# A change to a kernel

A Trainium2 kernel in Tile. Each change is traced through the code before it is run; then its result is given, and at the end why.

## The inputs

From the reference program:

~~~python
D_MODEL = 1024
BATCH = 1
SEQ = 128
DEPTH = 2
DEC_BATCH = 1
DEC_SEQ = 1024
PAST_LEN = 128
GRID_W = 64
EPS = 1e-6
D_CONV = 512
CONV_K = 31
NA_HEADS = 8
HEAD_DIM = 64
D_ATT = NA_HEADS * HEAD_DIM
NA_ROWS = 8
NA_COLS = 16
NA_QCB = 16
NA_KCB = NA_QCB + NA_COLS
ATT_SCALE = HEAD_DIM ** -0.5
Q_BLOCK = 128
D_IN_EVEN = 3 * D_CONV + 4 * D_ATT
SPLITS_EVEN = (D_CONV, 2 * D_CONV, 3 * D_CONV, 3 * D_CONV + D_ATT, 3 * D_CONV + 2 * D_ATT, 3 * D_CONV + 3 * D_ATT)
D_POOL = D_MODEL
POOL_WINDOWS = (2, 4, 8, 16)
POOL_GROUPS = 4
POOL_GD = D_POOL // POOL_GROUPS
kernel_name = 'hybrid_conv_natten_pool_diffusion_step'
_drawn_inputs = setup_inputs
def setup_inputs(seed: int = 0) -> dict:
    key = jax.random.key(seed)
    ks = jax.random.split(key, 32)
    def nrm(k, shape, s):
        return jax.random.normal(k, shape, jnp.float32) * s
    d = D_MODEL
    return {
        'x_prompt': nrm(ks[0], (BATCH, SEQ, d), 1.0),
        'x_sample': nrm(ks[1], (DEC_BATCH, DEC_SEQ, d), 1.0),
        'cache_k_0': nrm(ks[2], (DEC_BATCH, PAST_LEN, NA_HEADS, HEAD_DIM), 1.0),
        'cache_v_0': nrm(ks[3], (DEC_BATCH, PAST_LEN, NA_HEADS, HEAD_DIM), 1.0),
        'c': nrm(ks[4], (DEC_BATCH, d), 1.0),
        'c_ctx': nrm(ks[5], (d,), 1.0),
        'norm_g_0': 1.0 + nrm(ks[6], (d,), 0.02),
        'w_ada_0': nrm(ks[7], (d, 3 * d), 0.5 * d ** -0.5),
        'b_ada_0': nrm(ks[8], (3 * d,), 0.02),
        'w_in_0': nrm(ks[9], (d, D_IN_EVEN), d ** -0.5),
        'conv_w_0': nrm(ks[10], (CONV_K, D_CONV), CONV_K ** -0.5),
        'conv_b_0': nrm(ks[11], (D_CONV,), 0.01),
        'conv_ln_g_0': 1.0 + nrm(ks[12], (D_CONV,), 0.02),
        'conv_ln_b_0': nrm(ks[13], (D_CONV,), 0.01),
        'q_norm_0': 1.0 + nrm(ks[14], (HEAD_DIM,), 0.02),
        'k_norm_0': 1.0 + nrm(ks[15], (HEAD_DIM,), 0.02),
        'rpb_0': nrm(ks[16], (NA_HEADS, 2 * NA_ROWS - 1, 2 * NA_COLS - 1), 0.1),
        'w_out_0': nrm(ks[17], (D_CONV + D_ATT, d), (D_CONV + D_ATT) ** -0.5),
        'norm_g_1': 1.0 + nrm(ks[18], (d,), 0.02),
        'w_ada_1': nrm(ks[19], (d, 3 * d), 0.5 * d ** -0.5),
        'b_ada_1': nrm(ks[20], (3 * d,), 0.02),
        'w_in_1': nrm(ks[21], (d, 2 * D_POOL), d ** -0.5),
        'pool_w_1': nrm(ks[22], (POOL_GROUPS, POOL_GD, POOL_GD), POOL_GD ** -0.5),
        'pool_scale_1': 1.0 + nrm(ks[23], (D_POOL,), 0.02),
        'w_out_1': nrm(ks[24], (D_POOL, d), D_POOL ** -0.5),
    }
def setup_inputs(seed=0):
    import zlib
    import numpy as np
    out = dict(_drawn_inputs(seed))
    spreads = {}
    factors = {'cache_k_0': 7.048,
     'cache_v_0': 5.5,
     'norm_g_0': 2.836,
     'conv_b_0': 8.0,
     'conv_ln_g_0': 8.0,
     'conv_ln_b_0': 38.186,
     'q_norm_0': 8.0,
     'k_norm_0': 3.024,
     'rpb_0': 200.0,
     'norm_g_1': 8.0,
     'b_ada_1': 4.28,
     'pool_scale_1': 68.002}
    for name, (base, spread) in spreads.items():
        noise = np.random.default_rng([zlib.crc32(name.encode()), seed]).standard_normal(out[name].shape)
        drawn = base * np.exp(spread * noise) if base else spread * noise
        out[name] = jnp.asarray(drawn.astype(out[name].dtype))
    for name, factor in factors.items():
        out[name] = (out[name] * factor).astype(out[name].dtype)
    return out
~~~

## The kernel

This version passes the check below. Parts that the changes do not touch are left out, as marked.

~~~python
from collections import deque
from contextlib import ExitStack
import numpy as np
import concourse.bass as bass
import concourse.tile as tile
from concourse import mybir
from concourse.masks import make_identity
F32 = mybir.dt.float32
F32R = mybir.dt.float32r
AF = mybir.ActivationFunctionType
ALU = mybir.AluOpType
AX = mybir.AxisListType
P = 128
EPS = 1e-6
NEG = -1e30
D = 1024
G = 384
SLOT = 1536
WUNIT = 1024
V_C, V_CC, V_NG, V_BA, V_CB, V_LG, V_LB, V_PS, V_QN, V_KN = 0, 8, (16, 48), (24, 56), 80, 84, 88, 92, 100, 101
CB = (0, 8, 24, 32)
JT = (0, 1, 1, 2)
RS = ((0, 0, 0, 0, 0, 1, 2, 3), (4, 5, 6, 7, 8, 8, 8, 8))
DR0 = ((7, 6, 5, 4, 3, 3, 3, 3), (3, 3, 3, 3, 3, 2, 1, 0))
def body(tc, A, O):
    nc = tc.nc
    with ExitStack() as ctx:
        const = ctx.enter_context(tc.tile_pool(name="const", bufs=1))
        wp = ctx.enter_context(tc.tile_pool(name="wp", bufs=2))
        arena = ctx.enter_context(tc.tile_pool(name="arena", bufs=1))
        tmpp = ctx.enter_context(tc.tile_pool(name="tmpp", bufs=5))
        smp = ctx.enter_context(tc.tile_pool(name="smp", bufs=8))
        psp = ctx.enter_context(tc.tile_pool(name="psp", bufs=1, space=bass.MemoryType.PSUM))
        _body(tc, nc, A, O, const, wp, arena, tmpp, smp, psp)
def _body(tc, nc, A, O, const, wp, arena, tmpp, smp, psp):
    ve, se, gp, te, sy = nc.vector, nc.scalar, nc.gpsimd, nc.tensor, nc.sync
    uid = [0]
    def nm(s):
        uid[0] += 1
        return f"{s}_{uid[0]}"
    def slot(i, dtype=F32, name="s"):
        return arena.tile([P, SLOT], dtype, tag=f"S{i}", bufs=1, name=nm(name))
    def bank(tag):
        return psp.tile([P, 512], F32, tag=tag, bufs={"mm": 4, "tp": 2, "cv": 2}[tag], name=nm(tag))
    def tmp(name="t"):
        return tmpp.tile([P, 512], F32, tag="t", name=nm(name))
    def small(n=16, name="sm"):
        t = smp.tile([P, 16], F32, tag="sm", name=nm(name))
        return t[:, :n]
    def gr_tile(dtype=F32):
        return const.tile([P, 2048], dtype, tag="gr", name=nm("gr"))
    gr = gr_tile()
    def gtile(i):
        return gr[:, i * 512 : (i + 1) * 512]
    def f(ap):
        return ap.bitcast(F32)
    ident = const.tile([P, P], F32, name="ident")
    make_identity(nc, ident)
    mhalf = const.tile([P, 16], F32, name="mhalf")
    gp.memset(mhalf, -0.5)
    corr = {}
    for w in (2, 4, 8, 16):
        t = const.tile([P, w], F32, name=f"corr{w}")
        for i in range(w // 2):
            gp.memset(t[:, i : i + 1], float(w) / (w // 2 + i))
        for i in range(w // 2 - 1):
            gp.memset(t[:, w // 2 + i : w // 2 + i + 1], float(w) / (w - 1 - i))
        corr[w] = t
    rows = tmp("rows")
    for r0, src, n in (
        (V_C, A["c"][0], 8), (V_CC, A["c_ctx"], 8), (V_NG[0], A["norm_g_0"], 8), (V_BA[0], A["b_ada_0"], 24),
    ):
        (se if r0 == V_CC else sy).dma_start(rows[r0 : r0 + n, :P], src.rearrange("(r p) -> r p", p=P))
    XS = (12, 13, 14, 15, 17, 19, 20, 12, 13)
    def x_src(t):
        return A["x_prompt"][0] if t == 8 else A["x_sample"][0, t * P : (t + 1) * P, :]
    xt = {}
    def load_x(t):
        xt[t] = slot(XS[t], name="x")[:, :D]
        last["x"] = sy.dma_start(xt[t], x_src(t)).ins
    def rstd_of(ss, n, scale, width=1):
        r = small(width, "rstd")
        gp.tensor_scalar(r, ss, scale, EPS, ALU.mult, ALU.add)
        gp.tensor_tensor(r, r, mhalf[:, :width], ALU.pow)
        return r
    normal = set()
    def norm_x(t):
        if t in normal:
            return
        normal.add(t)
        if t not in xt:
            load_x(t)
        ss = small(1, "ss")
        se.activation(slot(18, name="junk")[:, :D], xt[t], AF.Square, accum_out=ss)
        r = rstd_of(ss, D, 1.0 / D)
        ve.tensor_scalar(xt[t], xt[t], r, None, ALU.mult)
    last = {}
    for t in range(3):
        load_x(t)
    NV, NV0 = 102, 48
    V = const.tile([P, NV], F32, name="V")
    vps = bank("tp")
    te.transpose(out=vps[:, :NV0], in_=rows[:NV0, :P], identity=ident[:NV0, :NV0])
    ve.tensor_copy(V[:, :NV0], vps[:, :NV0])
    th0 = small(16, "thc")
    se.activation(th0, V[:, :16], AF.Tanh, scale=0.5)
    cu = small(16, "cu")
    ve.scalar_tensor_tensor(cu, th0, 1.0, V[:, :16], ALU.add, ALU.mult)
    sc = const.tile([P, 8, 2], F32, name="sc")
    ve.tensor_scalar(sc.rearrange("p k c -> p c k"), cu.rearrange("p (c k) -> p c k", c=2), 0.5, None, ALU.mult)
    vq = const.tile([P, 12], F32, name="vq")
    qn8, lgh, lbh = vq[:, 0:1], vq[:, 1:5], vq[:, 5:9]
    kn = V[:, V_KN : V_KN + 1]
    convw = const.tile([P, 4, 32], F32, name="convw")
    rows2, cwn = tmp("rows2"), tmp("cwn")
    knb = const.tile([P, 64], F32, name="knb")
    late = [
        (rows2[r0 - NV0 : r0 - NV0 + n, :P], src.rearrange("(r p) -> r p", p=P))
        for r0, src, n in (
            (V_CB, A["conv_b_0"], 4), (V_NG[1], A["norm_g_1"], 8), (V_BA[1], A["b_ada_1"], 24),
            (V_LG, A["conv_ln_g_0"], 4), (V_LB, A["conv_ln_b_0"], 4), (V_PS, A["pool_scale_1"], 8),
        )
    ]
    for r0, src in ((V_QN, A["q_norm_0"]), (V_KN, A["k_norm_0"])):
        late.append((
            rows2[r0 - NV0 : r0 - NV0 + 1, :P].rearrange("o (a d) -> o a d", a=2),
            src.unsqueeze(0).unsqueeze(0).broadcast_to([1, 2, 64]),
        ))
    late.append((knb, A["k_norm_0"].unsqueeze(0).broadcast_to([P, 64])))
    late.append((cwn[:31, :], A["conv_w_0"]))
    def late_vectors():
        ps = bank("tp")
        te.transpose(out=ps[:, : NV - NV0], in_=rows2[: NV - NV0, :P], identity=ident[: NV - NV0, : NV - NV0])
        ve.tensor_copy(V[:, NV0:], ps[:, : NV - NV0])
        ve.tensor_scalar(qn8, V[:, V_QN : V_QN + 1], 0.125, None, ALU.mult)
        ve.tensor_scalar(lgh, V[:, V_LG : V_LG + 4], 0.5, None, ALU.mult)
        ve.tensor_scalar(lbh, V[:, V_LB : V_LB + 4], 0.5, None, ALU.mult)
        ps = bank("tp")
        for c in range(4):
            te.transpose(out=ps[:, c * 32 : c * 32 + 31], in_=cwn[:31, c * P : (c + 1) * P], identity=ident[:31, :31])
        ve.tensor_scalar(convw[:, :, :31], ps[:, :P].rearrange("p (c k) -> p c k", c=4)[:, :, :31], 0.5, None, ALU.mult)
    def split(raw, n=WUNIT, c=256):
        hi = wp.tile([P, WUNIT], F32R, tag="whi", bufs=4, name=nm("whi"))
        lo = wp.tile([P, WUNIT], F32R, tag="wlo", bufs=4, name=nm("wlo"))
        se.copy(hi[:, :n], raw[:, :n])
        ve.tensor_tensor(lo[:, :n], raw[:, :n], f(hi[:, :n]), ALU.subtract)
        return hi.rearrange("p (k c) -> p k c", c=c), lo.rearrange("p (k c) -> p k c", c=c)
    def load_raw0(c, u):
        wi = A["w_in_0"]
        mem = slot((18, 20)[c], name="raw")[:, :WUNIT] if u else None
        return load_raw([wi[:, c * P : (c + 1) * P], wi[:, 512 + c * P : 512 + (c + 1) * P]], (4 * u,), mem)[0]
    def load_raw(srcs, at=None, mem=None):
        raws = []
        if srcs and srcs[0].shape[1] == 512:
            for k0 in range(0, srcs[0].shape[0] // P, 2):
                raw = wp.tile([P, WUNIT], F32, tag="raw", bufs=2, name=nm("raw"))
# ... lines 157 to 160 left out
        for k0 in at or range(0, nk, 4):
            n = min(4, nk - k0)
            raw = mem if mem is not None else wp.tile([P, WUNIT], F32, tag="raw", bufs=2, name=nm("raw"))
# ... lines 164 to 172 left out
        return raws
    def wsl(units, part, k, c0, n):
        return units[k // 4][part][:, k % 4, c0 : c0 + n]
    def hsl(hs, part, k, g, a=0, n=G):
        return hs[g][k // 4][part][:, k % 4, a : a + n]
    def chain_ws(out, units, c0, hs, g, nk=8, ks=None):
        for k in ks or range(nk):
            for i, (a, b) in enumerate(((0, 0), (0, 1), (1, 0))):
                te.matmul(out, wsl(units, a, k, c0, P), hsl(hs, b, k, g), start=(k == 0 and i == 0), stop=(k == nk - 1 and i == 2))
    def chain_tok(out, units, hs, t):
        g, a = t // 3, (t % 3) * P
        for k in range(8):
            for i, (p, q) in enumerate(((0, 0), (0, 1), (1, 0))):
                te.matmul(out, hsl(hs, p, k, g, a, P), wsl(units, q, k, 0, 256), start=(k == 0 and i == 0), stop=(k == 7 and i == 2))
    streams, owed = [], [0.0]
    def bg(ns):
        owed[0] += ns
        i = 0
        while owed[0] > 0 and i < len(streams):
            v = next(streams[i], 0)
            if v == 0:
                del streams[i]
            elif v is None:
                i += 1
            else:
                owed[0] -= v
        owed[0] = min(owed[0], 0.0)
    def bg_until(cond):
        while streams and not cond():
            if next(streams[0], 0) == 0:
                del streams[0]
    def dma_later(dst, src):
        with tc.issue_after(last["x"]):
            last["d"] = sy.dma_start(dst, src)
    SH = [const.tile([P, 8, 2], F32, name=f"SH{l}") for l in range(2)]
    SC = [const.tile([P, 8, 2], F32, name=f"SC{l}") for l in range(2)]
    gsc = [tc.dram_tile([2, D], F32, name=f"gsc{l}") for l in range(2)]
    def fin_shift(l, dst, src, k0, n):
        b = V[:, V_BA[l] + k0 : V_BA[l] + k0 + n].unsqueeze(2).broadcast_to([P, n, 2])
        ve.tensor_tensor(dst[:, k0 : k0 + n, :], src, b, ALU.add)
    def fin_scale(l, dst, src, k0, n):
        b = V[:, V_BA[l] + 8 + k0 : V_BA[l] + 8 + k0 + n].unsqueeze(2).broadcast_to([P, n, 2])
        g = V[:, V_NG[l] + k0 : V_NG[l] + k0 + n].unsqueeze(2).broadcast_to([P, n, 2])
        ve.tensor_tensor(dst[:, k0 : k0 + n, :], src, b, ALU.add)
        ve.scalar_tensor_tensor(dst[:, k0 : k0 + n, :], dst[:, k0 : k0 + n, :], 1.0, g, ALU.add, ALU.mult)
    WAS = (0, 1, 4, 5, 2, 3, 6, 7, 8, 9, 10, 11, 16, 21, 22, 23)
    ads = [const.tile([P, P], F32, name=f"ads{i}") for i in range(2)]
    for t in ads:
        gp.memset(t, 0.0)
    for t in range(3):
        norm_x(t)
    first_w, wt = {}, {}
    def load_wada(m):
        for kh in range(2):
            for x in range(2):
                t = slot(WAS[4 * m + 2 * kh + x], name="wada")[:, :D].rearrange("p (k c) -> p k c", c=256)
                c0 = x * D + m * 256
                sy.dma_start(t, A["w_ada_0"][kh * 512 : (kh + 1) * 512, c0 : c0 + 256].rearrange("(k p) c -> p k c", p=P))
                wt[m, kh, x] = t
                if m and late:
                    sy.dma_start(*late.pop(0))
    def load_w0(c, u):
        first_w[c, u] = split(*load_raw0(c, u))
    load_wada(0)
    load_w0(0, 0)
    for t in range(3, 6):
        load_x(t)
    load_w0(1, 0)
    load_wada(1)
    load_wada(2)
    load_w0(0, 1)
    load_w0(1, 1)
    load_wada(3)
    adb = {}
    def ada0_rows(m):
        b = adb[m] = bank("tp")
        for k in range(8):
            for x in range(2):
                for q in range(2):
                    r = 32 * (2 * x + q)
                    te.matmul(
                        b[r : r + 2, :P], sc[:, k, :], wt[m, k // 4, x][:, k % 4, q * P : (q + 1) * P],
                        start=(k == 0), stop=(k == 7), tile_position=(0, r),
                    )
        t = ads[m % 2]
        for r in range(0, P, 32):
            ve.tensor_copy(t[r : r + 2, :], b[r : r + 2, :P])
    def ada0_cols(m):
        adt = adb[m][:, P : 2 * P]
        te.transpose(out=adt[:, :98], in_=ads[m % 2][:98, :], identity=ident[:98, :98])
        av = adt.rearrange("p (x q c) -> p x q c", x=2, q=2)
        fin_shift(0, SH[0], av[:, 0, :, 0:2], 2 * m, 2)
        fin_scale(0, SC[0], av[:, 1, :, 0:2], 2 * m, 2)
    ADS = (14, 15, 17, 16, 12, 13)
    adq = deque()
    def ada_strips(l, col, n, fin):
        st = {}
        def step(k):
            w = slot(ADS[st_i[0] % len(ADS)], name="wad")[:, : 4 * n]
            st_i[0] += 1
            dma_later(w, A[f"w_ada_{l}"][k * P : (k + 1) * P, col : col + 4 * n])
            if k == 0:
                st["b"] = bank("tp")
            for q in range(4):
                r = 32 * q
                te.matmul(
                    st["b"][r : r + 2, :n], sc[:, k, :], w[:, q * n : (q + 1) * n],
                    start=(k == 0), stop=(k == 7), tile_position=(0, r),
                )
            if k == 7:
                fin(st["b"])
        for k in range(8):
            adq.append(lambda k=k: step(k))
    st_i = [0]
    def ada_steps(n=None):
        while adq and n != 0:
            adq.popleft()()
            n = None if n is None else n - 1
    def ada_cols(l, b, c0):
        t = tmp("adr")
# ... lines 293 to 309 left out
    def ada_gate(l, b, n, q0, a0):
        r, hb = tmp("gr"), tmp("gb")
        g0 = 0
        for q in range(q0, 4):
            a = a0 if q == q0 else 0
            p = slice(32 * q, 32 * q + 2)
            src = A[f"b_ada_{l}"][2 * D + g0 : 2 * D + g0 + n - a]
            sy.dma_start(hb[p, a:n], src.unsqueeze(0).broadcast_to([2, n - a]))
            ve.tensor_tensor(r[p, a:n], b[p, a:n], hb[p, a:n], ALU.add)
            ve.tensor_scalar(r[p, a:n], r[p, a:n], 0.5, None, ALU.mult)
            sy.dma_start(gsc[l][:, g0 : g0 + n - a], r[p, a:n])
            g0 += n - a
    def ada_rest():
        def fin11(b):
            ada_cols(1, b, 12)
            ada_gate(1, b, G, 1, P)
        ada_strips(0, 2 * D, 256, lambda b: ada_gate(0, b, 256, 0, 0))
        ada_strips(1, 0, G, lambda b: ada_cols(1, b, 0))
        ada_strips(1, 4 * G, G, fin11)
    def load_gates(l):
        gt = {}
        for c in range(2):
            for hf in range(2):
                gt[c, hf] = gtile(2 * c + hf)
                sy.dma_start(gt[c, hf], gsc[l][c : c + 1, hf * 512 : (hf + 1) * 512].broadcast_to([P, 512]))
        return gt
    def make_h(g, src, l, hs):
        for k in range(8):
            h_chunk(g, src, l, hs, k, "tp" if k % 2 == 0 else "cv")
    def h_chunk(g, src, l, hs, k, tag):
        b = bank(tag)
        for i in range(3):
            te.transpose(out=b[:, i * P : (i + 1) * P], in_=src[i][:, k * P : (k + 1) * P], identity=ident)
        hi, lo = hsl(hs, 0, k, g), hsl(hs, 1, k, g)
        t = tmp("h")
        for a, e, c in ((0, G, 0),) if g < 2 else ((0, 256, 0), (256, G, 1)):
            s, o = SC[l][:, k, c : c + 1], SH[l][:, k, c : c + 1]
            se.activation(t[:, a:e], b[:, a:e], AF.Identity, bias=o, scale=s)
        ve.tensor_copy(hi, t[:, :G])
        (ve if k % 2 else gp).tensor_tensor(lo, t[:, :G], f(hi), ALU.subtract)
    def hslots(ids):
        return [
            tuple(slot(i, F32R, "h").rearrange("p (k t) -> p k t", t=G) for i in ids[2 * kh : 2 * kh + 2]) for kh in range(2)
        ]
    h0 = {}
    def make_h0(g):
        h0[g] = hslots(range(4 * g, 4 * g + 4))
        for t in range(3 * g, 3 * g + 3):
            norm_x(t)
        make_h(g, [xt[t] for t in range(3 * g, 3 * g + 3)], 0, h0)
    def first_chains():
        bs = {(0, 0): (bank("mm"), bank("mm")), (1, 0): (bank("mm"), bank("mm")), (0, 1): (bank("cv"), bank("cv"))}
        def C(k, which=((0, 0), (1, 0), (0, 1))):
            for x, g in which:
                w = [first_w[x, 0], first_w[x, 1]]
                for i in range(2):
                    chain_ws(bs[x, g][i][:, :G], w, i * P, h0, g, ks=(k,))
        def T(k, g):
            h_chunk(g, [xt[t] for t in range(3 * g, 3 * g + 3)], 0, h0, k, "tp")
        h0[0] = hslots(range(4))
        ada0_rows(0)
        ada0_cols(0)
        T(0, 0)
        T(1, 0)
        for k in range(2):
            C(k, ((0, 0),))
        for t in range(3, 6):
            norm_x(t)
        h0[1] = hslots(range(4, 8))
        for k in range(2):
            C(k, ((1, 0),))
        T(0, 1)
        T(1, 1)
        ada0_rows(1)
        for k in range(2):
            C(k, ((0, 1),))
        ada0_cols(1)
        for k in (2, 3):
            for g in range(2):
                T(k, g)
        for m in (2, 3):
            ada0_rows(m)
            C(2 * m - 2)
            ada0_cols(m)
            T(2 * m, 0)
            T(2 * m, 1)
            C(2 * m - 1, ((0, 0), (1, 0)))
            T(2 * m + 1, 0)
            T(2 * m + 1, 1)
            C(2 * m - 1, ((0, 1),))
        for x in bs:
            for k in (6, 7):
                C(k, (x,))
        return bs
    vs = tc.dram_tile([D, 512], F32, name="vscr")
    y0d = tc.dram_tile([9 * P, D], F32, name="y0scr")
    VP = const.tile([P, 512], F32, name="VP")
    US = (21, 22, 23)
    UW = 1198
    PIECES = {0: ((0, G, 0),), 1: ((G, G, 0),), 2: ((2 * G, 256, 0), (1024 + 15, P, 256))}
    zc, za, qkn = {}, {}, {}
    ut = {}
    def silu2(ps, out, n=G):
        th = tmp("th")
        se.activation(th[:, :n], ps, AF.Tanh, scale=0.5)
        ve.scalar_tensor_tensor(out, th[:, :n], 1.0, ps, ALU.add, ALU.mult)
    NPTS = (6, 14, 15, 15)
    ready, done, accs = {}, [], {}
    def pool_tap(c, g, k):
        u = ut[c]
        if g not in zc:
            zc[g] = slot(18 + g, name="zc").rearrange("p (k t) -> p k t", t=G)
        z = zc[g][:, c, :]
        w = convw[:, c, k : k + 1]
        pr = z if k == 0 else gr[:, 1200 + (k % 2) * 400 : 1200 + (k % 2) * 400 + G]
        for off, n, o in PIECES[g]:
            src = u[:, off + k : off + k + n]
            if k == 0:
                se.activation(pr[:, o : o + n], src, AF.Identity, bias=V[:, V_CB + c : V_CB + c + 1], scale=w)
            else:
                se.activation(pr[:, o : o + n], src, AF.Copy, scale=w)
        if k:
            gp.tensor_tensor(z, z, pr, ALU.add)
    def tap(c, g, k):
        u = ut[c]
        if k == NPTS[c]:
            accs[c, g] = bank("cv")
        z = zc[g][:, c, :]
        for off, n, o in PIECES[g]:
            src = u[:, off + k : off + k + n]
            acc = accs[c, g][:, o : o + n]
            zp = z[:, o : o + n]
            ve.scalar_tensor_tensor(
                zp if k == 30 else acc, src, convw[:, c, k : k + 1], zp if k == NPTS[c] else acc, ALU.mult, ALU.add
            )
    def conv_stream():
        seq = [(c, g) for c in range(4) for g in range(3)]
        ahead = 0
        for i, (c, g) in enumerate(seq):
            while ready.get(c, 0) < min(3, g + 2):
                yield None
            for k in range(ahead, NPTS[c]):
                pool_tap(c, g, k)
            ahead = 0
            for k in range(NPTS[c], 31):
                tap(c, g, k)
                if i + 1 < len(seq) and ahead < NPTS[seq[i + 1][0]] and ready.get(seq[i + 1][0], 0) >= min(3, seq[i + 1][1] + 2):
                    pool_tap(*seq[i + 1], ahead)
                    ahead += 1
                yield 480.0 if g < 2 else 530.0
            if g == 2:
                done.append(c)
    normed = []
    def ln_stream():
        for g in range(3):
            for v in layer_norm(g):
                yield v
            normed.append(g)
    def layer_norm(g):
        st, bs = {}, []
        def stats_in(i):
            b = bank("tp")
            for c in range(4):
                te.transpose(out=b[:, c * P : (c + 1) * P], in_=zc[g][:, c, i * P : (i + 1) * P], identity=ident)
            bs.append(b)
        def stats(i):
            b = bs.pop(0)
            s6, mv = small(6, "bn"), small(2, "mv")
            ve.bn_stats(s6, b)
            ve.bn_aggr(mv, s6)
            r = rstd_of(mv[:, 1:2], 1, 1.0)
            mr = small(1, "mr")
            ve.tensor_scalar(mr, mv[:, 0:1], r, -1.0, ALU.mult, ALU.mult)
            y = gtile(i)
            se.activation(y, b, AF.Identity, bias=mr, scale=r)
            st[i] = y
        def act_in(c):
            b = bank("tp")
            for i in range(3):
                te.transpose(out=b[:, i * P : (i + 1) * P], in_=st[i][:, c * P : (c + 1) * P], identity=ident)
            bs.append(b)
        def act(c):
            b = bs.pop(0)
            x2 = tmp("x2")
            se.activation(x2[:, :G], b[:, :G], AF.Identity, bias=lbh[:, c : c + 1], scale=lgh[:, c : c + 1])
            th = tmp("th")
            se.activation(th[:, :G], x2[:, :G], AF.Tanh)
            ve.scalar_tensor_tensor(zc[g][:, c, :], th[:, :G], 1.0, x2[:, :G], ALU.add, ALU.mult)
        stats_in(0)
        yield 300.0
        for i in range(3):
            stats(i)
            if i < 2:
                stats_in(i + 1)
            yield 1200.0
        act_in(0)
        yield 300.0
        for c in range(4):
            act(c)
            if c < 3:
                act_in(c + 1)
            yield 900.0
    def p_ab(c):
        def glu(c, g, pa_, pb_):
            if g == 0:
                ut[c] = slot(US[c], name="u")[:, :UW] if c < 3 else gr[:, :UW]
                gp.memset(ut[c][:, 0:15], 0.0)
                gp.memset(ut[c][:, 1039:1054], 0.0)
                gp.memset(ut[c][:, 1182:1197], 0.0)
            th = tmp("th")
            se.activation(th[:, :G], pb_[:, :G], AF.Tanh, scale=0.5)
            for a, n, d in ((0, G, 15 + g * G),) if g < 2 else ((0, 256, 15 + 768), (256, P, 1054)):
                ve.scalar_tensor_tensor(ut[c][:, d : d + n], th[:, a : a + n], 1.0, pa_[:, a : a + n], ALU.add, ALU.mult)
            ready[c] = g + 1
        def chains(x, g, W):
            pa_, pb_ = bank("mm"), bank("mm")
            chain_ws(pa_[:, :G], W, 0, h0, g)
            chain_ws(pb_[:, :G], W, P, h0, g)
            glu(x, g, pa_, pb_)
        def fn(W):
            if c == 0:
                with tc.manual_schedule(engines={mybir.EngineType.PE}):
                    bs = first_chains()
                late_vectors()
                for x, g in bs:
                    glu(x, g, *bs[x, g])
                make_h0(2)
                chains(1, 1, units[1])
            for g in range(2 if c < 2 else 0, 3):
                chains(c, g, W)
                bg(6000)
                ada_steps(2 if c else 1)
        return fn
    def p_v(vb):
        def fn(W):
            for t in range(0, 9, 2):
                b = bank("mm")
                n = min(2, 9 - t)
                for i in range(n):
                    chain_tok(b[:, i * 256 : (i + 1) * 256], W, h0, t + i)
                if t == 8:
                    se.copy(VP[:, vb * 256 : (vb + 1) * 256], b[:, :256])
                else:
                    s = tmp("vst")
                    se.copy(s, b)
                    se.dma_start(
                        vs[t * P : (t + 2) * P, vb * 256 : (vb + 1) * 256].rearrange("(a p) c -> p a c", p=P),
                        s.rearrange("p (a c) -> p a c", a=2),
                    )
                bg(4500)
                ada_steps(1)
            if vb == 1:
                se.dma_start(O[3][0], VP.rearrange("p (h d) -> p h d", d=64))
        return fn
    def qk_at(t, pr):
        return qkn[t // 3, pr // 2][:, t % 3, (pr % 2) * 256 : (pr % 2) * 256 + 256]
    def p_qk(pr):
        def fn(W):
            if pr == 0:
                ada_steps()
            if pr == 2:
                bg_until(lambda: len(done) >= 1)
            for t in range(0, 9, 2):
                n = min(2, 9 - t)
                b = bank("mm")
                for i in range(n):
                    chain_tok(b[:, i * 256 : (i + 1) * 256], W, h0, t + i)
                sq = tmp("sq")
                se.activation(sq[:, : n * 256], b[:, : n * 256], AF.Square)
                ss = small(4 * n, "ssq")
                ve.tensor_reduce(ss, sq[:, : n * 256].rearrange("p (h d) -> p h d", d=64), AX.X, ALU.add)
                r = rstd_of(ss, 64, 1.0 / 64, 4 * n)
                for i in range(n):
                    tt = t + i
                    if (tt // 3, pr // 2) not in qkn:
                        qkn[tt // 3, pr // 2] = slot(12 + (tt // 3) * 2 + pr // 2, name="qk").rearrange("p (t c) -> p t c", c=512)
                    ve.tensor_tensor(
                        qk_at(tt, pr).rearrange("p (h d) -> p h d", d=64),
                        b[:, i * 256 : (i + 1) * 256].rearrange("p (h d) -> p h d", d=64),
                        r[:, 4 * i : 4 * i + 4].unsqueeze(2).broadcast_to([P, 4, 64]),
                        ALU.mult,
                    )
                if t == 8:
                    s = tmp("kst")
                    gp.tensor_tensor(
                        s[:, :P].rearrange("p (h d) -> p h d", d=64),
                        qk_at(8, pr)[:, P:].rearrange("p (h d) -> p h d", d=64),
                        knb.unsqueeze(1).broadcast_to([P, 2, 64]),
                        ALU.mult,
                    )
                    gp.dma_start(O[2][0, :, 2 * pr : 2 * pr + 2, :], s[:, :P].rearrange("p (h d) -> p h d", d=64))
                bg(3200)
        return fn
    def p_gb(blk):
        def fn(W):
            if blk == 0:
                bg_until(lambda: len(done) >= 3)
                streams.append(ln_stream())
            for s in range(2):
                for g in range(3):
                    if g not in za:
                        za[g] = slot(21 + g, name="za").rearrange("p (k t) -> p k t", t=G)
                    b = bank("mm")
                    chain_ws(b[:, :G], W, s * P, h0, g)
                    silu2(b[:, :G], za[g][:, 2 * blk + s, :])
                    bg(1500)
# ... lines 616 to 630 left out
    TB = tc.dram_tile([16, 3, 8, 15, 32], F32, name="tbias")
    def bias_table():
        t = slot(16, name="neg")
        gp.memset(t[:, :1440], NEG)
        dma_later(TB.rearrange("a b c d e -> (a b) (c d e)"), t[:, :1440])
        rp = A["rpb_0"]
        cs = 3 * 8 * 15 * 32
        def fill(jt, cq, n, w0, dw, i0, di):
            dst = bass.AP(TB.tensor, TB.offset + cq * cs + jt * 3840 + w0, [[32, 120], [cs + dw, n], [1, 16]])
            src = bass.AP(rp.tensor, rp.offset + i0, [[31, 120], [di, n], [1, 16]])
            sy.dma_start(dst, src)
# ... lines 642 to 646 left out
    EX = tc.dram_tile([8, 16, 3, 8, 256], F32, name="texp")
    def bias_windows():
        for m in range(8):
            sy.dma_start(
                EX[m].rearrange("q j h k -> (q j h) k"),
                TB[:, :, :, 7 - m : 15 - m, :].rearrange("q j h r w -> (q j h) (r w)"),
            )
    hold = {}
    BS = ((0, 1), (6, 7))
    QS = ((2, 3), (10, 11))
    KS = ((4, 5), (9, 12))
    VS = ((None, 8), (14, 16))
    bias = {}
    def bias_init(hf):
        for e in range(2):
            bias[hf, e] = slot(BS[hf][e], name="bias").rearrange("p (j k) -> p j k", k=512)
            win = bias[hf, e][:, :, 128:512] if hf == 0 else bias[hf, e][:, :, 0:384]
            cx = bias[hf, e][:, :, 0:128] if hf == 0 else bias[hf, e][:, :, 384:512]
            (gp if hf else ve).memset(win, NEG)
            (gp if hf else ve).memset(cx, 0.0)
    def bias_load(pr, hf):
        runs = ((0, 5), (5, 6), (6, 7), (7, 8)) if hf == 0 else ((0, 1), (1, 2), (2, 3), (3, 4), (4, 8))
        for e in range(2):
            h = 2 * pr + e
            for a, b in runs:
                off = 128 + RS[0][a] * 32 if hf == 0 else (RS[1][a] - 4) * 32
                m = 7 - DR0[hf][a]
                sy.dma_start(
                    bias[hf, e][a * 16 : b * 16, :, off : off + 256],
                    EX[m : m + b - a, :, :, h, :].rearrange("m q j k -> (m q) j k"),
                )
    vwd = tc.dram_tile([4, 5, P, 512], F32, name="vwin")
    def ctx_v():
        flat = A["cache_v_0"][0].rearrange("m h d -> m (h d)")
        s = flat.rearrange("(r w) c -> r w c", r=4)
        for j in range(4):
            rot = CB[j] % 32
            if rot == 0:
                dma_later(vwd[j, 4], flat)
            else:
                d = vwd[j, 4].rearrange("(r w) c -> r w c", r=4)
                dma_later(d[:, : 32 - rot, :], s[:, rot:, :])
                dma_later(d[:, 32 - rot :, :], s[:, :rot, :])
    def v_windows():
        for j in range(4):
            sy.dma_start(
                vwd[j, 0:4].rearrange("x (r w) c -> (x r) (w c)", r=4),
                vs.rearrange("(g w) c -> g w c", w=64)[:, CB[j] : CB[j] + 32, :].rearrange("g w c -> g (w c)"),
            )
    def v_load(pr):
        vw = {}
        for jj in range(2):
            x = VS[pr % 2][jj]
            t = (slot(x, name="vw") if x is not None else gr_tile())[:, :1280].rearrange("p (x c) -> p x c", c=P)
            sy.dma_start(t, vwd[2 * jj : 2 * jj + 2, :, :, pr * P : (pr + 1) * P].rearrange("j x m c -> m (j x) c"))
            for j in range(2):
                vw[2 * jj + j] = [t[:, 5 * j + x, :] for x in range(5)]
        return vw
    qkT = {}
    H = (slice(0, 64), slice(64, 128))
    def prep(pr):
        st = {}
        def two_parts(b, hi, lo, sc_):
            se.activation(hi, b, AF.Copy, scale=sc_)
            return lambda: ve.scalar_tensor_tensor(lo, b, sc_, f(hi), ALU.mult, ALU.subtract)
        def q_half(i, tag):
            if i == 0:
                st["q"] = [slot(x, F32R, "q")[:, :D] for x in QS[pr % 2]]
            b = bank(tag)
            for t in range(4):
                o = b.rearrange("p (j r c) -> p r j c", j=4, c=16)[:, 2 * t : 2 * t + 2, :, :]
                te.transpose(out=o, in_=qk_at(4 * i + t, pr)[:, 0:P], identity=ident)
            o = slice(i * 512, (i + 1) * 512)
            return two_parts(b, st["q"][0][:, o], st["q"][1][:, o], qn8)
        def k_half(i, tag):
            b = bank(tag)
            for t in range(4):
                te.transpose(out=b[:, t * P : (t + 1) * P], in_=qk_at(4 * i + t, pr)[:, P : 2 * P], identity=ident)
            if i == 0:
                st["k"] = [slot(x, F32R, "k") for x in KS[pr % 2]]
            o = slice(256 + i * 512, 768 + i * 512)
            return two_parts(b, st["k"][0][:, o], st["k"][1][:, o], kn)
        def rest(tag):
# ... lines 730 to 741 left out
            def later():
                ve.tensor_tensor(lv, cx, f(hv), ALU.subtract)
                ve.tensor_scalar(qc[:, 0:P], b[:, 0:P], qn8, None, ALU.mult)
                ve.tensor_scalar(qc[:, P : 2 * P], b[:, P : 2 * P], kn, None, ALU.mult)
                for x in (kh, kl):
                    gp.tensor_scalar(x[:, 1280:1536], f(x[:, 0:256]), 1.0, 0.0, ALU.mult, ALU.add)
            return later
        return [lambda x: q_half(0, x), lambda x: q_half(1, x), lambda x: k_half(0, x), lambda x: k_half(1, x), rest]
    def za_tok(c, a, n):
        out = []
        while n > 0:
            g = a // G
            m = min(n, (g + 1) * G - a)
            out.append((za[g][:, c, a - g * G : a - g * G + m], m))
            a, n = a + m, n - m
        return out
    def scores(step):
# ... lines 759 to 762 left out
        def matmuls(i):
# ... lines 764 to 770 left out
            ps.append(wp.tile([P, 2, 512], F32, tag="whi", bufs=4, name=nm("p")))
            sts.append(small(8, "st"))
            for e in range(2):
                ve.tensor_tensor_reduce(
                    out=ps[i][:, e, :], in0=bs[e], in1=bias[hf, e][:, JT[j], :], scale=-1.0, scalar=3e38, op0=ALU.add, op1=ALU.min,
                    accum_out=sts[i][:, e : e + 1],
                )
        def exp(i, e):
            p, st = ps[i][:, e, :], sts[i]
            se.activation(p, p, AF.Exp, bias=st[:, e : e + 1], scale=-1.0, accum_out=st[:, 2 + e : 3 + e])
        def norm(i):
            st = sts[i]
            ve.reciprocal(st[:, 4:6], st[:, 2:4])
            for e in range(2):
                gp.tensor_scalar(ps[i][:, e, :], ps[i][:, e, :], st[:, 4 + e : 5 + e], 0.0, ALU.mult, ALU.add)
        return matmuls, exp, norm, ps
    def turn(tb, p):
        for x in range(4):
            te.transpose(out=tb[:, x * P : (x + 1) * P], in_=p[:, x * P : (x + 1) * P], identity=ident)
# ... lines 790 to 800 left out
        def gate():
            r = 0
            for zp, m in za_tok(pr, hf * 512, 512):
                nr = m // 64
                zv = zp.rearrange("p (r c) -> p r c", c=64)[:, :, 16 * j0 : 16 * j0 + 32].rearrange("p r (j c) -> p r j c", j=2)
                ov = ob[:, : 2 * P].rearrange("p (j r c) -> p r j c", j=2, c=16)[:, r : r + nr, :, :]
                ve.tensor_tensor(zv, ov, zv, ALU.mult)
                r += nr
        return gate
    def prompt_attention(pr):
# ... lines 811 to 813 left out
        def first(tag):
# ... lines 815 to 817 left out
            for e in range(2):
                ve.tensor_reduce(st[:, e : e + 1], bs[e][:, :P], AX.X, ALU.max)
            ve.tensor_scalar(st[:, 2:4], st[:, 0:2], -1.0, None, ALU.mult)
            for e in range(2):
                se.activation(pp[:, e * P : (e + 1) * P], bs[e][:, :P], AF.Exp, bias=st[:, 2 + e : 3 + e], accum_out=st[:, 4 + e : 5 + e])
            def later():
                ve.reciprocal(st[:, 6:8], st[:, 4:6])
                for e in range(2):
                    gp.tensor_scalar(pp[:, e * P : (e + 1) * P], pp[:, e * P : (e + 1) * P], st[:, 6 + e : 7 + e], 0.0, ALU.mult, ALU.add)
            return later
        def second(tag):
            tb = bank(tag)
            for e in range(2):
                te.transpose(out=tb[:, e * P : (e + 1) * P], in_=pp[:, e * P : (e + 1) * P], identity=ident)
            return lambda: ve.tensor_copy(pp[:, 2 * P : 4 * P], tb[:, : 2 * P])
        def third(tag):
            ob = bank(tag)
            for e in range(2):
                te.matmul(
                    ob[64 * e : 64 * e + 64, :P], VP[:, pr * P + 64 * e : pr * P + 64 * e + 64], pp[:, (2 + e) * P : (3 + e) * P],
                    start=True, stop=True,
                )
            zv = za[2][:, pr, 256:384]
            return lambda: ve.tensor_tensor(zv, ob[:, :P], zv, ALU.mult)
        return first, second, third
    STEPS = [(pr, hf, j0) for pr in range(4) for hf in range(2) for j0 in (0, 2)]
    def attention_ahead(g):
        if g == 0:
            bias_init(0)
            bias_load(0, 0)
        elif g == 1:
            for piece in prep(0):
                piece("cv")()
            bias_init(1)
            bias_load(0, 1)
            with tc.issue_after(last["ck"]):
                hold["V"] = v_load(0)
    def first_scores():
        mm, ex, norm, ps = hold["S"] = scores(STEPS[0])
        for i in range(2):
            mm(i)
            for e in range(2):
                ex(i, e)
            norm(i)
    def new_pt():
        return [wp.tile([P, 2, 512], F32, tag="wlo", bufs=4, name=nm("pt")) for _ in range(2)]
    def attention():
        E = mybir.EngineType
        with tc.manual_schedule(engines={E.PE, E.Activation, E.DVE}):
            attention_steps()
    def attention_steps():
        nonlocal gr
        n = len(STEPS)
        sc_, vw, pts = {0: hold["S"]}, {0: hold["V"]}, {}
        right = load_right(0, (13, 15, 17, 2, 3, 4))
        for s in range(n + 1):
            i, pr = s % 4, s // 4
            last_ = pr == 3
            nxt = None
            if s + 1 < n:
                nxt = sc_[s + 1] = scores(STEPS[s + 1])
# ... lines 879 to 882 left out
            if i == 0 and pr < 4:
                pieces = prep(pr + 1) if pr < 3 else []
                prompt = prompt_attention(pr)
                ab = ([*prompt, None], [None] * 4) if last_ else ((pieces[0], pieces[2], pieces[4], prompt[1]), (pieces[1], pieces[3], prompt[0], prompt[2]))
            if s == n - 2:
                zs_part(0, 0)
# ... lines 889 to 892 left out
            if s == n:
                out0_ahead(1)
                units[L0_AT] = [split(*r) for r in raws[L0_AT]]
            if nxt:
                nxt[1](0, 0)
            a = ab[0][i]("cv") if s < n and ab[0][i] else None
            gate = values(STEPS[s - 1], pts.pop(s - 1), vw[STEPS[s - 1][0]]) if s else None
            if nxt:
                nxt[1](0, 1)
# ... lines 902 to 919 left out
            if nxt:
                nxt[1](1, 1)
            b = ab[1][i]("tp") if ab[1][i] else None
            tb = bank("tp")
            turn(tb, ps[1][:, 1, :])
# ... lines 925 to 934 left out
            if s == n - 3:
                gr = gr_tile()
                hold["gate"] = load_gates(0)
                y_of(0)
# ... lines 939 to 941 left out
    def load_right(l, ids, ahead=2):
        hi = [slot(i, F32R, "wrh").rearrange("p (k c) -> p k c", c=512) for i in ids[:3]]
        lo = [slot(i, F32R, "wrl").rearrange("p (k c) -> p k c", c=512) for i in ids[3:]]
        rvs = []
        def load(k0):
            raw = wp.tile([P, WUNIT], F32, tag="raw", bufs=2, name=nm("raw"))
            rvs.append(raw.rearrange("p (k c) -> p k c", c=512))
            sy.dma_start(rvs[-1], A[f"w_out_{l}"][k0 * P : (k0 + 2) * P, 512:1024].rearrange("(k p) c -> p k c", p=P))
# ... lines 950 to 963 left out
    def zsplit(zt, t, ids):
        g, a = t // 3, (t % 3) * P
        hi, lo = (slot(i, F32R, "zs")[:, :D].rearrange("p (k t) -> p k t", t=P) for i in ids)
        for kh in range(2):
            zpart((hi, lo), zt[g, kh][:, :, a : a + P], kh)
        return hi, lo
    def zpart(zs, src, kh):
        hi, lo = (z[:, 4 * kh : 4 * kh + 4, :] for z in zs)
        se.copy(hi, src)
        ve.tensor_tensor(lo, src, f(hi), ALU.subtract)
    def out_left(zs, WL, c0=0, n=512):
        b = bank("mm")
        for k in range(8):
            for i, (p, q) in enumerate(((0, 0), (0, 1), (1, 0))):
                te.matmul(b[:, c0 : c0 + n], zs[p][:, k, :], WL[k // 2][q][:, k % 2, c0 : c0 + n], start=(k == 0 and i == 0), stop=(k == 7 and i == 2))
        return b
    def out_right(zs, WR):
        b = bank("mm")
        for k in range(8):
            for i, (p, q) in enumerate(((0, 0), (0, 1), (1, 0))):
                te.matmul(b, zs[p][:, k, :], WR[q][k // 3][:, k % 3, :], start=(k == 0 and i == 0), stop=(k == 7 and i == 2))
        return b
    def add_gated(y, b, hf, gate):
        t = tmp("og")
        ve.tensor_tensor(t, b, gate, ALU.mult)
        yv = y[:, hf * 512 : (hf + 1) * 512]
        gp.tensor_tensor(yv, yv, t, ALU.add)
# ... lines 991 to 993 left out
    def y_of(t):
        y0[t] = slot((0, 1, 6, 16)[t % 4], name="y")[:, :D]
        sy.dma_start(y0[t], x_src(t))
    def zs_part(t, kh):
        g, a = t // 3, (t % 3) * P
        if t not in zs0:
            zs0[t] = [slot(i, F32R, "zs")[:, :D].rearrange("p (k t) -> p k t", t=P) for i in ((5, 8), (7, 9))[t % 2]]
        zpart(zs0[t], (zc, za)[kh][g][:, :, a : a + P], kh)
    def out0_ahead(t):
        first_out[t] = out_right(zs0[t], hold["R"])
    def out0(WL, WR, gate):
        xn = []
        for t in range(9):
# ... lines 1007 to 1011 left out
            zs, y = zs0[t], y0[t]
            b = first_out.get(t) or out_right(zs, WR)
            add_gated(y, b, 1, gate[c, 1])
            add_gated(y, out_left(zs, WL), 0, gate[c, 0])
            gp.dma_start(y0d[t * P : (t + 1) * P, :], y)
            s2 = small(2, "ss2")
            for hf in range(2):
                j = tmp("junk")
                se.activation(j, y[:, hf * 512 : (hf + 1) * 512], AF.Square, accum_out=s2[:, hf : hf + 1])
            ss = small(1, "ss")
            ve.tensor_tensor(ss, s2[:, 0:1], s2[:, 1:2], ALU.add)
            r = rstd_of(ss, D, 1.0 / D)
            ve.tensor_scalar(y, y, r, None, ALU.mult)
            xn.append(y)
            if t % 3 == 2:
# ... lines 1027 to 1030 left out
    def out1(WL, WR, gate, z1):
        pend = None
        for t in range(9):
            y = slot((17, 16, 0, 1)[t % 4], name="y")[:, :D]
            sy.dma_start(y, y0d[t * P : (t + 1) * P, :])
            zs = zsplit(z1, t, ((19, 22), (13, 15))[t % 2])
# ... lines 1037 to 1050 left out
    UPS = (0, 1)
    DS = ((2, 3), (6, 7))
    z1, dd = {}, {}
    PU0, PU1, PUW = 8, 8 + 1024 + 8, 8 + 1024 + 8 + 128 + 8
    SEG = ((0, PU0, G, 0, 1, 0), (1, PU0 + G, G, 0, 0, 0), (2, PU0 + 2 * G, 256, 0, 0, 1), (2, PU1, P, 256, 1, 1))
    def p_u(gi_):
        def fn(W):
            w = 2 << gi_
            for s in range(2):
                u = slot(UPS[s], name="up")[:, :PUW]
                gp.memset(u[:, 0:PU0], 0.0)
                gp.memset(u[:, PU0 + 1024 : PU1], 0.0)
                gp.memset(u[:, PU1 + P : PUW], 0.0)
                for g in range(3):
                    b = bank("mm")
                    chain_ws(b[:, :G], W, s * P, h1, g)
                    if g < 2:
                        se.copy(u[:, PU0 + g * G : PU0 + (g + 1) * G], b[:, :G])
                    else:
                        se.copy(u[:, PU0 + 768 : PU0 + 1024], b[:, :256])
                        se.copy(u[:, PU1 : PU1 + P], b[:, 256:G])
                    bg(2500)
                hi, lo = (slot(i, F32R, "d")[:, : 3 * G] for i in DS[s])
                dd[s] = (hi, lo)
                streams.append(pool_stream(u, hi, lo, w))
        return fn
    def pool_stream(u, hi, lo, w):
        for seg in SEG:
            pool_seg(u, seg, hi, lo, w)
            yield 1000.0 + 500 * w.bit_length()
# ... lines 1081 to 1106 left out
    def p_g(gi_):
        def fn(W):
            for s in range(2):
                k = 2 * gi_ + s
                for g in range(3):
                    if (g, k // 4) not in z1:
                        z1[g, k // 4] = slot(Z1S[g][k // 4], name="z1").rearrange("p (k t) -> p k t", t=G)
                    b = bank("mm")
                    chain_ws(b[:, :G], W, s * P, h1, g)
                    silu2(b[:, :G], z1[g, k // 4][:, k % 4, :])
                    bg(3500)
        return fn
    def p_pool(gi_):
        def fn(W):
            bg_until(lambda: False)
            for s in range(2):
                k = 2 * gi_ + s
                for g in range(3):
                    b = bank("mm")
                    n = 0
                    for kk in range(2):
                        for p, q in ((0, 0), (0, 1), (1, 0)):
                            te.matmul(
                                b[:, :G], wsl(W, p, kk, s * P, P), dd[kk][q][:, g * G : (g + 1) * G], start=(n == 0), stop=(n == 5)
                            )
                            n += 1
                    zv = z1[g, k // 4][:, k % 4, :]
                    ve.scalar_tensor_tensor(zv, b[:, :G], V[:, V_PS + k : V_PS + k + 1], zv, ALU.mult, ALU.mult)
        return fn
    wi0, wi1 = A["w_in_0"], A["w_in_1"]
    items = []
    for c in range(4):
        items.append(([wi0[:, c * P : (c + 1) * P], wi0[:, 512 + c * P : 512 + (c + 1) * P]], p_ab(c)))
    for vb in range(2):
        items.append(([wi0[:, 2560 + vb * 256 : 2560 + (vb + 1) * 256]], p_v(vb)))
    for pr in range(4):
        items.append(([wi0[:, 1536 + pr * P : 1536 + (pr + 1) * P], wi0[:, 2048 + pr * P : 2048 + (pr + 1) * P]], p_qk(pr)))
    for blk in range(2):
        items.append(([wi0[:, 3072 + blk * 256 : 3072 + (blk + 1) * 256]], p_gb(blk)))
    def keep(key, then=None):
        def fn(W):
            hold[key] = W
            if then:
                then()
        return fn
    items.append(([wi0[:, 1024:1280]], keep("GA")))
    items.append(([wi0[:, 1280:1536]], lambda W: p_ga(hold["GA"], W)))
    L0_AT = len(items) + 1
    items.append(([], lambda W: attention()))
    items.append(([A["w_out_0"][0:512, 0:512]], keep("L0")))
    def go_out0():
        out0(hold["L0"] + hold["L1"], hold["R"], hold["gate"])
    items.append(([A["w_out_0"][512:1024, 0:512]], keep("L1", go_out0)))
    for gi_ in range(4):
        items.append(([wi1[:, gi_ * 256 : (gi_ + 1) * 256]], p_u(gi_)))
        items.append(([wi1[:, 1024 + gi_ * 256 : 1024 + (gi_ + 1) * 256]], p_g(gi_)))
        items.append(([A["pool_w_1"][gi_]], p_pool(gi_)))
    items.append(([A["w_out_1"][0:512, 0:512]], keep("L0")))
    def go_out1():
        *_, WR = load_right(1, (10, 11, 12, 14, 18, 21))
        gate = load_gates(1)
        out1(hold["L0"] + hold["L1"], WR, gate, z1)
    items.append(([A["w_out_1"][512:1024, 0:512]], keep("L1", go_out1)))
    ada_rest()
    streams.append(conv_stream())
    raws = {0: (), 1: ()}
    units = {c: [first_w[c, 0], first_w[c, 1]] for c in range(2)}
    def ensure(i_split, i_raw):
        for j in range(len(items)):
            if j <= i_raw and j not in raws:
                raws[j] = load_raw(items[j][0])
            if j <= i_split and j not in units:
                units[j] = [split(*r) for r in raws[j]]
    ahead = {0: (1, 1), L0_AT - 3: (1, 1), L0_AT - 2: (0, 0), L0_AT - 1: (0, 0), L0_AT: (1, 1), L0_AT + 1: (0, 1), len(items) - 3: (1, 1), len(items) - 2: (1, 1)}
    for i in range(len(items)):
        a, b = ahead.get(i, (1, 2))
        ensure(i + a, i + b)
        if i == 1:
            bias_table()
        if i == 7:
            bias_windows()
        if i == 8:
            ctx_v()
            v_windows()
        items[i][1](units[i])
_INS = ['x_prompt', 'x_sample', 'cache_k_0', 'cache_v_0', 'c', 'c_ctx', 'norm_g_0', 'w_ada_0', 'b_ada_0',
        'w_in_0', 'conv_w_0', 'conv_b_0', 'conv_ln_g_0', 'conv_ln_b_0', 'q_norm_0', 'k_norm_0', 'rpb_0',
        'w_out_0', 'norm_g_1', 'w_ada_1', 'b_ada_1', 'w_in_1', 'pool_w_1', 'pool_scale_1', 'w_out_1']
_OUTS = [(1, 128, 1024), (1, 1024, 1024), (1, 128, 8, 64), (1, 128, 8, 64)]
def kernel(**inputs):
    import numpy as _np
    import concourse.bacc as _bacc
    from concourse.bass_utils import run_bass_kernel_spmd as _run
    nc = _bacc.Bacc("TRN2", target_bir_lowering=False, num_devices=1)
    arrays, a_in, a_out = {}, {}, []
    for name in _INS:
        a = _np.ascontiguousarray(inputs[name])
        arrays[f"in_{name}"] = a
        a_in[name] = nc.dram_tensor(f"in_{name}", a.shape, mybir.dt.from_np(a.dtype), kind="ExternalInput").ap()
    for i, shape in enumerate(_OUTS):
        a_out.append(nc.dram_tensor(f"out_{i}", shape, mybir.dt.float32, kind="ExternalOutput").ap())
    with tile.TileContext(nc, schedule_with_timeline_sim=True) as tc:
        body(tc, a_in, a_out)
    r = _run(nc, [arrays], core_ids=[0])
    return tuple(r.results[0][f"out_{i}"] for i in range(len(_OUTS)))
~~~

## The check

Each version is built for the chip and then run in the instruction-level simulator with its race detector on. The run must end, and the outputs must be finite and agree with the reference within bounds. A version can fail by a data race, a semaphore race, a deadlock, NaN or inf, wrong values, a read of memory that it has not written, or a refusal by the build. The simulator fills memory that was never written with NaN and refuses most reads of bytes that still belong to an earlier tile. Tile gives a tile its slot at its first write; tiles of one tag take their slots in the order in which the code first writes them, while other ready work may be reordered; a deadlock over slots is found when the kernel is built. The race detector takes semaphore waits and drains, with what follows from them, as order. Queue order serves between TensorE's matmuls and transposes, except in the row-tile case below; on another engine it does not order a compute instruction's write after an earlier compute instruction's read, whatever the distance. It also counts as data races, when nothing orders them, two engines on one PSUM bank and 32-partition quadrant, reads included; two matmuls from different row tiles of one tiling mode into one bank and quadrant; and two Pool instructions in which different Q7 cores both read or both write the same 16 partitions, the cores being counted from each operand's start partition. A wait on an engine's compute instruction covers its earlier compute instructions. Most reads of SBUF or PSUM bytes last written under another tensor's name are refused, padding included.

## Change 1, to the kernel above

~~~diff
--- before.py
+++ after.py
@@ -231,18 +231,20 @@
                 wt[m, kh, x] = t
                 if m and late:
                     sy.dma_start(*late.pop(0))
-    def load_w0(c, u):
-        first_w[c, u] = split(*load_raw0(c, u))
+    raw0 = {}
+    def split_w0(c, u):
+        first_w[c, u] = split(*raw0[c, u])
     load_wada(0)
-    load_w0(0, 0)
+    raw0[0, 0] = load_raw0(0, 0)
     for t in range(3, 6):
         load_x(t)
-    load_w0(1, 0)
+    raw0[1, 0] = load_raw0(1, 0)
     load_wada(1)
     load_wada(2)
-    load_w0(0, 1)
-    load_w0(1, 1)
+    raw0[0, 1] = load_raw0(0, 1)
+    raw0[1, 1] = load_raw0(1, 1)
     load_wada(3)
+    split_w0(0, 0)
     adb = {}
     def ada0_rows(m):
         b = adb[m] = bank("tp")
@@ -361,7 +363,7 @@
         bs = {(0, 0): (bank("mm"), bank("mm")), (1, 0): (bank("mm"), bank("mm")), (0, 1): (bank("cv"), bank("cv"))}
         def C(k, which=((0, 0), (1, 0), (0, 1))):
             for x, g in which:
-                w = [first_w[x, 0], first_w[x, 1]]
+                w = [first_w[x, 0], first_w.get((x, 1))]
                 for i in range(2):
                     chain_ws(bs[x, g][i][:, :G], w, i * P, h0, g, ks=(k,))
         def T(k, g):
@@ -375,6 +377,7 @@
             C(k, ((0, 0),))
         for t in range(3, 6):
             norm_x(t)
+        split_w0(1, 0)
         h0[1] = hslots(range(4, 8))
         for k in range(2):
             C(k, ((1, 0),))
@@ -393,9 +396,13 @@
             ada0_cols(m)
             T(2 * m, 0)
             T(2 * m, 1)
+            if m == 2:
+                split_w0(0, 1)
             C(2 * m - 1, ((0, 0), (1, 0)))
             T(2 * m + 1, 0)
             T(2 * m + 1, 1)
+            if m == 2:
+                split_w0(1, 1)
             C(2 * m - 1, ((0, 1),))
         for x in bs:
             for k in (6, 7):
@@ -528,8 +535,11 @@
             glu(x, g, pa_, pb_)
         def fn(W):
             if c == 0:
-                with tc.manual_schedule(engines={mybir.EngineType.PE}):
+                E = mybir.EngineType
+                with tc.manual_schedule(engines={E.PE, E.Activation, E.DVE}):
                     bs = first_chains()
+                units.update({x: [first_w[x, 0], first_w[x, 1]] for x in range(2)})
+                W = units[0]
                 late_vectors()
                 for x, g in bs:
                     glu(x, g, *bs[x, g])
@@ -1170,7 +1180,7 @@
     ada_rest()
     streams.append(conv_stream())
     raws = {0: (), 1: ()}
-    units = {c: [first_w[c, 0], first_w[c, 1]] for c in range(2)}
+    units = {0: None, 1: None}
     def ensure(i_split, i_raw):
         for j in range(len(items)):
             if j <= i_raw and j not in raws:
~~~

### Trace

1. The hunks, in order.
- Hunk 1: `load_w0` is cut in two. The four `load_raw0` calls keep their places and now fill `raw0`; only `split_w0(0, 0)` follows, after `load_wada(3)`. It touches tag `raw` (bufs 2), arena tags S18 and S20, and tags `whi`/`wlo` (bufs 4).
- Hunk 2: `C` takes `first_w.get((x, 1))`, which may be None.
- Hunk 3: `split_w0(1, 0)` goes after `norm_x(3..5)` in `first_chains`.
- Hunk 4: at m == 2, `split_w0(0, 1)` goes after `T(4, 1)` and `split_w0(1, 1)` after `T(5, 1)`.
- Hunk 5: `manual_schedule` now also covers Activation and DVE; `units` and `W` are set after `first_chains`.
- Hunk 6: `units` starts as `{0: None, 1: None}`.

2. Python names and None values. The main loop calls `ensure(1, 1)` at i = 0. Keys 0 and 1 are present in both `raws` and `units`, so nothing is loaded and `items[0][1](None)` runs. Inside, `units.update(...)` and `W = units[0]` come before `chains(1, 1, units[1])` and `chains(c, g, W)`. `units` is a local of `_body`, bound before the call. At i = 1 the lookup `units[1]` returns the new list. This closes.

3. Is a None weight unit ever indexed? `wsl` uses `units[k // 4]`, so unit 1 is needed from k = 4. The C calls before the m loop have k = 0 and 1. In the loop, m = 2 gives `C(2)`, then `C(3, ((0, 0), (1, 0)))`, then `C(3, ((0, 1),))`. m = 3 gives `C(4)` and `C(5)`, after which come k = 6 and 7. Both u = 1 splits stand inside m = 2, before `C(4)`. Unit 0 of x = 1 is first used by `C(k, ((1, 0),))`, after `split_w0(1, 0)`. Every lookup finds a pair of tiles.

4. Tags `whi` and `wlo`. Four splits take four slots each, and bufs is 4. The next splits come from `ensure(2, 3)` at i = 1, after all of `items[0]`, and they follow the old order 0,0 / 1,0 / then the u = 1 pair. The new order of first writes is (0,0), (1,0), (0,1), (1,1), the same as before. There is no cycle here.

5. Tag `raw`, bufs 2. `raw0[0, 0]` and `raw0[1, 0]` fill both slots, since `mem` is None for u = 0 and `load_raw` then takes a `wp` tile. No third `raw` tile is written until `ensure` at i = 1. Holding both until their splits blocks nobody.

6. The u = 1 raws do not use that tag: `mem = slot((18, 20)[c], name="raw")[:, :WUNIT] if u else None`. So `raw0[0, 1]` lives in arena S18 and `raw0[1, 1]` in S20, each tag with bufs=1. The DMA lines of `load_raw` are left out, but `raw = mem if mem is not None else ...` shows that this tile is the one filled, and `split` reads it through `se.copy(hi[:, :n], raw[:, :n])` and the `ve.tensor_tensor` subtract.

7. Who else takes S20 between load and split? `XS` puts x tile 6 in S20 (`XS[6]` = 20). `load_x(6)` is first called from `norm_x(6)` in `make_h0(2)`, after `first_chains`. `zc` takes `slot(18 + g)`, so g = 2 is S20, and that is later still. S20 closes.

8. Who else takes S18 between load and split? `norm_x` contains `se.activation(slot(18, name="junk")[:, :D], xt[t], AF.Square, accum_out=ss)`, a fresh S18 tile per call. The calls for t = 0, 1, 2 stand before `load_w0`'s old place, so they are released before the raw DMA. In `first_chains`, `for t in range(3, 6): norm_x(t)` runs next. `normal` holds only {0, 1, 2} at that time, so all three calls emit the Square.

9. The order of S18 owners in the code is therefore junk(0), junk(1), junk(2), raw(0,1), junk(3), junk(4), junk(5). The accessors of raw(0,1) are now its DMAs and the two instructions of `split_w0(0, 1)`, which the code writes at m == 2, well after junk(5). Before the change the split stood right behind the load, so raw(0,1) was released before junk(3) needed the slot.

10. Can the slot be handed over early? A tile's release depends on all its accessors, and first writes of one tag follow code order. With bufs=1 junk(3) cannot get S18 until the `se.copy` and the DVE subtract of `split_w0(0, 1)` have run. Could the scheduler move that split forward to break the tie? Hunk 5 answers: the block is `tc.manual_schedule(engines={E.PE, E.Activation, E.DVE})`, so ACT keeps code order. On ACT the Square of `norm_x(3)` stands before the `se.copy` of `split_w0(0, 1)`. The Square waits for S18's release, and the release waits for a copy behind the Square on the same engine. This is a closed cycle.

11. Would the cycle remain if ACT order were only advisory? PE was manual already. The split's ACT copy needs only the raw DMAs and a `whi` slot, so a free scheduler might hoist it, but the hunk explicitly removes that freedom. DVE has the same shape: `ve.tensor_scalar(xt[3], ...)` needs `r`, hence `ss` from the blocked Square, and stands ahead of the subtract that also holds the release.

12. Remaining places, briefly. In `h_chunk` the Identity activations, the `ve.tensor_copy(hi, ...)` and the odd-k subtracts keep code order, each after its transposes. `ada0_rows(0)` needs `load_wada(0)` in S0, S1, S4 and S5. `h0[0]` for k = 0 and 1 writes S0 and S1 after `ada0_rows(0)` has read them, and k = 4 first writes S2 and S3 after `ada0_rows(1)`. `h0[1]` takes S4 and S5 likewise. None of these adds a second cycle. The new ops are the old ones with the same operands, so no engine or memory rule changes.

13. Weighing. Names, None units, `whi`/`wlo`, `raw` and S20 all close. S18 does not: junk(3) needs the slot held by raw(0,1), whose last readers are later on the in-order ACT and DVE lists. Because slot waits are resolved at build time, the forecast is that the build reports a deadlock before any simulation. Stale data or a race would need the slot to be given out early, which the release rule excludes.

Verdict before the run: it deadlocks (chance of passing: 3 in 100).

### Result

The version deadlocked.

~~~text
DeadlockException: Deadlock detected!
Tile neg_168_1030 (needed by I-1031, InstMemset from kernel.py::644) is waiting for a slot of tag 'S16' of pool 'arena' (bufs=1); all of that tag's slots are held by wada_39_220.
Tile u_112_738 (needed by I-739, InstMemset from kernel.py::523) is waiting for a slot of tag 'S21' of pool 'arena' (bufs=1); all of that tag's slots are held by wada_40_223.
Tile u_114_745 (needed by I-746, InstMemset from kernel.py::523) is waiting for a slot of tag 'S22' of pool 'arena' (bufs=1); all of that tag's slots are held by wada_41_226.
Tile u_182_1178 (needed by I-1179, InstMemset from kernel.py::523) is waiting for a slot of tag 'S23' of pool 'arena' (bufs=1); all of that tag's slots are held by wada_42_228.
Tile x_121_759 (needed by I-760, InstDMACopy from kernel.py::80) is waiting for a slot of tag 'S20' of pool 'arena' (bufs=1); all of that tag's slots are held by raw_38_217.
Tile x_125_768 (needed by I-769, InstDMACopy from kernel.py::80) is waiting for a slot of tag 'S12' of pool 'arena' (bufs=1); all of that tag's slots are held by x_3_116.
Tile x_129_777 (needed by I-778, InstDMACopy from kernel.py::80) is waiting for a slot of tag 'S13' of pool 'arena' (bufs=1); all of that tag's slots are held by x_4_118.
Tile raw_161_1013 (needed by I-1014, InstDMACopy from kernel.py::167) is waiting for a slot of tag 'raw' of pool 'wp' (bufs=2); all of that tag's slots are held by raw_160_1010, raw_28_187.
Tile bias_528_4636 (needed by I-4637, InstMemset from kernel.py::675) is waiting for a slot of tag 'S0' of pool 'arena' (bufs=1); all of that tag's slots are held by h_51_248.
Tile bias_529_4639 (needed by I-4640, InstMemset from kernel.py::675) is waiting for a slot of tag 'S1' of pool 'arena' (bufs=1); all of that tag's slots are held by h_52_249.
Tile junk_61_322 (needed by I-323, InstActivation from kernel.py::94) is waiting for a slot of tag 'S18' of pool 'arena' (bufs=1); all of that tag's slots are held by raw_37_214.
[cut]
~~~

## Trying a fix

Step 10 found it: junk_61_322 (I-323) waits for S18, held by raw_37_214, whose split is behind it on ACT. The other printed waits sit downstream; the message is cut. The Square's unread output needs a place other than S18; `gr` is idle then, so the late splits stay.

~~~diff
--- before.py
+++ after.py
@@ -92,5 +92,5 @@
             load_x(t)
         ss = small(1, "ss")
-        se.activation(slot(18, name="junk")[:, :D], xt[t], AF.Square, accum_out=ss)
+        se.activation(gr[:, :D], xt[t], AF.Square, accum_out=ss)
         r = rstd_of(ss, D, 1.0 / D)
         ve.tensor_scalar(xt[t], xt[t], r, None, ALU.mult)
~~~

Without junk tiles, S18 passes from raw(0,1) to `zc[0]`, first written after the split. `gr` has 2048 columns and no earlier user; all `norm_x` calls precede its convolution and layer-norm uses, so no space is added. Repeated unread writes to `gr` are write-after-write pairs that Tile must order. The remaining risk is a second slot cycle under ACT and DVE order; the printed tile lifetimes show none. Chance of passing: 84 in 100.

The patched version passed the check.

The run confirms that no second slot cycle stood behind the first and that the repeated unread writes to `gr` pass; it does not show the patched version on a chip, where it was not run. The patch cures the fault and keeps every hunk of the change. It adds one order: later users of `gr` columns 0 to 1023 now follow the Squares.

## Why change 1 failed

A tile with bufs=1 gives up its slot only after its last accessor, and first writes of one tag follow code order, so the next owner must not stand ahead of that accessor on an engine held to code order. Step 10's release rule, the check's slot rules and the `manual_schedule` line give this. Before the change, `load_w0(0, 1)` split the raw at once, ahead of those Squares, and only PE was in manual order.

On a chip. The build stops while the instructions are being ordered, so no program exists and nothing reaches a chip.

The trace in hindsight. The forecast was right. Step 10 decided it, resting on the owner order set out in step 9, and the message names that tag, holder and waiter. It also fits step 7's reading of S20, which is freed only by `split_w0(1, 1)`, past the stop. Step 11's case, a free scheduler hoisting the copy, was not run. Step 6 named the unseen DMA lines of `load_raw` and relied on printed lines alone; the message confirms that a raw tile holds S18. The patched version settles that no second cycle stood behind this one, as step 12 held.

To carry over. When the last accessor of a tile whose tag has no free slot is moved later, or its engine is put in manual order, list every request for that tag, scratch outputs included, that now falls between the tile's first write and that accessor, and check whether the accessor waits for one of them, for instance by the held order of an engine or through data.
